# A change to a kernel

A Trainium2 kernel in raw Bass. Each change is traced through the code before it is run; then its result is given, and at the end why.

## The inputs

From the reference program:

~~~python
D_MODEL = 1024
BATCH = 1
SEQ = 512
DEPTH = 1
CHUNK = 64
N_META = 16
Q_BLOCK = 128
HEAD_DIM = 64
N_HEADS_FOX = 8
N_HEADS_SB = 8
WIDTH_FOX = N_HEADS_FOX * HEAD_DIM
WIDTH_SB = N_HEADS_SB * HEAD_DIM
D_FF = 2816
CONV_WIDTH = 3
EPS = 1e-6
SPLIT_SIZES = (WIDTH_FOX, WIDTH_FOX, WIDTH_FOX, N_HEADS_FOX,
               WIDTH_SB, WIDTH_SB, WIDTH_SB, D_MODEL, D_MODEL)
PROJ_WIDTH = sum(SPLIT_SIZES)
SPLIT_POINTS = tuple(sum(SPLIT_SIZES[:i + 1]) for i in range(len(SPLIT_SIZES) - 1))
GRID_W = 64
ATTN_HEADS = 8
ATTN_KV_HEADS = 2
ATTN_HEAD_DIM = 64
ATTN_WIDTH = ATTN_HEADS * ATTN_HEAD_DIM
KV_WIDTH = ATTN_KV_HEADS * ATTN_HEAD_DIM
ROPE_THETA = 10000.0
MLSTM_HEADS = 4
MLSTM_HEAD_DIM = 128
MLSTM_WIDTH = MLSTM_HEADS * MLSTM_HEAD_DIM
MLSTM_CHUNK = 64
CONV_WIDTH_2 = 5
N_GATES = 4 * MLSTM_HEADS
FORGET_BIAS_LO = 3.0
FORGET_BIAS_HI = 6.0
MIX_WIDTH = ATTN_WIDTH + MLSTM_WIDTH
IN_PROJ_WIDTH = ATTN_WIDTH + 2 * KV_WIDTH + 4 * MLSTM_WIDTH + N_GATES
def setup_inputs(seed=0):
    out = dict(first_inputs(seed))
    for name, value in second_inputs(seed + 1).items():
        if name != "x":
            out[name + "_2"] = value
    return out
def setup_inputs(seed=0):
    import zlib
    import numpy as np
    out = dict(_drawn_inputs(seed))
    spreads = {}
    factors = {'conv_b': 3.401,
     'b_ada_2': 2.848,
     'norm_mix_g_2': 8.0,
     'q_norm_g_2': 8.0,
     'k_norm_g_2': 8.0,
     'conv_b_2': 200.0,
     'mlstm_norm_g_2': 32.52,
     'norm_ffn_g_2': 6.052,
     'final_norm_g_2': 22.935}
    for name, (base, spread) in spreads.items():
        noise = np.random.default_rng([zlib.crc32(name.encode()), seed]).standard_normal(out[name].shape)
        drawn = base * np.exp(spread * noise) if base else spread * noise
        out[name] = jnp.asarray(drawn.astype(out[name].dtype))
    for name, factor in factors.items():
        out[name] = (out[name] * factor).astype(out[name].dtype)
    return out
~~~

## The kernel

This version passes the check below. Parts that the changes do not touch are left out, as marked.

~~~python
from contextlib import ExitStack
import numpy as np
import concourse.bass as bass
from concourse import mybir
F = mybir.dt.float32
R = mybir.dt.float32r
ALU = mybir.AluOpType
ACT = mybir.ActivationFunctionType
AX = mybir.AxisListType
P = 128
T1 = 528
Q0 = 12
TQ = T1 - Q0
# ... lines 14 to 19 stand in the diff
             ("gb", 1), ("mg", 4))
VEC = {}
_at = 0
for _n, _w in VEC_PARTS:
# ... lines 24 to 48 stand in the diff
for _i in range(4):
    _chunk(("wout", _i), 2048)
for _i in range(22):
    _chunk(("up", _i), 2048)
for _i in range(22):
    _chunk(("down", _i), 1024)
for _i in range(96):
    _chunk(("ada", _i), 512)
for _n, _c in (("q2", 1), ("kq", 1), ("qk2", 4), ("o2", 2)):
    for _i in range(_c):
        _chunk((_n, _i), 2048)
for _n in ("wo2a", "wo2b"):
    for _i in range(4):
        _chunk((_n, _i), 1024)
_chunk(("q3", 0), 1024)
for _i in range(4):
    _chunk(("v5", _i), 1288)
_chunk(("gt2", 0), 1024)
for _i in range(22):
# ... lines 68 to 74 stand in the diff
ORDER += [("gb", 0), ("gb", 1), ("wob", 0), ("gb", 2), ("wob", 1), ("gb", 3), ("wob", 2), ("wob", 3)]
ORDER += [("wout", _i) for _i in range(4)] + [("up", _i) for _i in range(22)] + [("down", _i) for _i in range(22)]
ORDER += [("q2", 0), ("kq", 0), ("q3", 0), ("v5", 0), ("v5", 1), ("gt2", 0), ("o2", 0), ("o2", 1)]
ORDER += [("qk2", _i) for _i in range(4)] + [("v5", 2), ("v5", 3)] + [("wo2a", _i) for _i in range(4)]
ORDER += [("wo2b", _i) for _i in range(4)] + [("gu2", _i) for _i in range(22)] + [("down2", _i) for _i in range(22)]
AT = {c: n for n, c in enumerate(ORDER)}
FILL_B = []
for _p in range(4):
# ... lines 83 to 89 stand in the diff
                   ("mm_y", 2, [("woa", _i) for _i in range(4)] + [("wob", _i) for _i in range(4)]), ("mm_wout", 2, [("wout", _i) for _i in range(4)]),
                   ("mm_up", 2, [("up", _i) for _i in range(22)]), ("mm_v5", 4, [("v5", _i) for _i in range(2)]),
                   ("mm_cv", 2, [("qk2", _i) for _i in range(4)]), ("mm_o2", 2, [("o2", _i) for _i in range(2)]),
                   ("mm_w2a", 2, [("wo2a", _i) for _i in range(4)]), ("mm_w2b", 2, [("wo2b", _i) for _i in range(4)]),
                   ("mm_gu", 2, [("gu2", _i) for _i in range(22)])):
    for _i, _c in enumerate(_l):
        USED[_c] = (_s, _n * (_i + 1))
for _i, _c in enumerate(("va", "vb")):
    USED[_c, 0], USED[_c, 1] = ("mm_v", 9 * _i + 4), ("mm_v", 9 * _i + 9)
# ... lines 99 to 113 left out
W_OFF = {}
for _i in range(2):
    _n = AT["down2", _i]
    _free = [max(fast_left(4 * (_n % 2) + _o + _z) for _z in range(2)) for _o in range(3)]
    W_OFF[_n] = 512 * _free.index(min(_free))
# ... lines 119 to 126 left out
for _d, _n in enumerate(("down", "down2")):
    for _i in range(22):
        USED[_n, _i] = ("mm_dn", dn_count(_d, _i // 11, _i % 11, 3 if _i % 11 == 10 else 1))
# ... lines 130 to 141 left out
    name, c, i, parts = FILL_A[f]
# ... lines 143 to 153 left out
for _g in range(2):
    for _c in range(11):
        _n = ((2, 2) + (1,) * 9, (2,) * 5 + (1,) * 3 + (0,) * 3)[_g][_c]
# ... lines 157 to 181 left out
def halves(ap):
    return ap.rearrange("p (a n) -> p a n", a=2)
def span(d, i):
    return (128 * i, T2) if d == 0 else (0, 128 * i + 128)
def build(nc, W, XT, VECS, CONS, ROPE, OUT):
    with ExitStack() as ctx:
        S = {n: ctx.enter_context(nc.semaphore(n)) for n in SEMS + DMA_SEMS}
        count = [0]
        def sb(st, shape, dt=F, side=None):
            count[0] += 1
# ... lines 192 to 207 stand in the diff
        h = sb(ctx, [P, 8, T1])
        modc = sb(ctx, [P, 48])
        gm1 = sb(ctx, [P, 8])
        gm2 = sb(ctx, [P, 8])
        bcol = vec[:, VEC["g0"]:VEC["g0"] + 4]
        condc = vec[:, VEC["c2"]:VEC["c2"] + 8]
        rst = sb(ctx, [P, T1])
# ... lines 215 to 217 left out
        xnh = sb(b1, [P, 8, T1], R)
        xnl = sb(b1, [P, 8, T1], R)
        oa = sb(b1, [P, 8, T1], R)
        oah, oal = oa[:, 0:4, :], oa[:, 4:8, :]
        s_x, s_fox, s_b, s_foxw = ExitStack(), ExitStack(), ExitStack(), ExitStack()
        xuh, xul = sb(s_x, [P, 8, T1], R, side="right"), oa
        s_x.close()
        qkb = sb(s_b, [P, 8, T1], side="right")
        vb = sb(s_b, [P, 5, 512], side="right")
        qka = sb(s_fox, [P, 8, T1])
        va = sb(s_fox, [P, 5, 512])
# ... lines 229 to 234 stand in the diff
        s_foxw.close()
        s_fox.close()
        s_sb, s_m1 = ExitStack(), ExitStack()
# ... lines 238 to 241 left out
        kq = [sb(s_sb, [P, 2, T2]) for _ in range(2)]
        kt = sb(s_sb, [P, 2, T2])
# ... lines 244 to 269 left out
        for _i in range(2):
# ... lines 271 to 349 left out
        cf, cu, cs = sq[0][0:8, :], sq[1][0:8, :], tmp[0][0:8, :]
        QT, QB = (4, 0, 1, 2, 3), (0, 1, 2, 3, 5)
        WB = (0, 1, 2, 3, 4, 5, 6, 0)
        units = [(hd, d, q, (q if d == 0 else 3 - q)) for hd in range(4) for d in range(2) for q in range(4)]
        def bank(b, n, rows=slice(0, P), off=0):
            return psf[rows, 512 * b + off:512 * b + off + n]
        def pair(b, w, off=0):
# ... lines 357 to 361 left out
        def heads_of(g):
            b = 3 + 2 * (g % 2)
            return ps[:, b:b + 2, 0:258].rearrange("p b (j c) -> p b j c", j=2)
        def four(ap):
# ... lines 366 to 376 stand in the diff
            return x[:, n % 2, 1024 * z:1024 * z + 1024]
        def norm_acc(i):
            return (tmp[1] if i in (2, 4) else rst)[:, 0:NORM_N[i]]
# ... lines 380 to 385 left out
        block = ctx.enter_context(nc.Block())
        @block.sync
        def _(sp_):
            def weights(n):
                at, width = W_AT[ORDER[n]]
                if n >= 2:
                    sp_.wait_ge(S["w_hi"], split_count(n - 2))
# ... lines 393 to 399 stand in the diff
                if n == 0:
                    sp_.wait_ge(S["o_hi"], 6)
                    sp_.wait_ge(S["o_lo"], 6)
                if n == 48:
                    sp_.wait_ge(S["rs_b"], 8)
                if n >= 3:
                    sp_.wait_ge(S["a_acc"], n - 2)
                sp_.dma_start(raw(n)[:, :], W[128 * at:128 * (at + width)].rearrange("(p n) -> p n", p=128)
                              ).then_inc(S[f"d_ro{n % 3}"], 16)
            sp_.dma_start(vec[:, :], VECS).then_inc(S["d_vec"], 16)
            at = W_AT[ORDER[0]][0]
            for k in range(8):
                if k % 2 == 0:
                    c = slice(256 * k, 256 * k + 512)
# ... lines 414 to 420 stand in the diff
                if n % 2 == 0 and n > 0:
                    weights(AT["ga", 0] + n // 2 + 1)
                for a in ada_to(n, 18):
                    ada(a)
            for n in range(AT["ga", 0] + 10, AT["up", 0] + 2):
                weights(n)
# ... lines 427 to 436 left out
            for t in range(4):
                sp_.wait_ge(S["ev_dn_a"], 5 + t)
                sp_.dma_start(OUT[t][:, 0:512], aG[:, 2 * t, :]).then_inc(S["d_out"], 16)
                sp_.wait_ge(S["out_s"], t + 1)
                sp_.dma_start(OUT[t][:, 512:1024], aG[:, 2 * t + 1, :]).then_inc(S["d_out"], 16)
            sp_.wait_ge(S["d_out"], 128)
        @block.gpsimd
        def _(po):
            def rstd(i, n):
                po.wait_ge(S["eps"], i + 1)
# ... lines 447 to 463 left out
            rstd(5, 4)
            rstd(6, 4)
# ... lines 466 to 475 stand in the diff
                return pe.matmul(out, wl, xh, start=False, stop=last)
            def tile(w, i, m, kt, xh, xl, c0, parts, b, xl_need=None):
                for q, n in enumerate(parts):
                    a = c0 + sum(parts[:q])
                    for k in range(kt):
                        c = slice(128 * i, 128 * i + m)
                        if xl_need is not None and q == 0:
                            pe.wait_ge(S[xl_need[0]], xl_need[1] + k + 1)
                        ins = three(bank(b + q, n, slice(0, m)), w[0][:, k, c], w[1][:, k, c], xh[:, k, a:a + n],
                                    xl[:, k, a:a + n], k == 0, k == kt - 1)
                return ins
            def wide_tiles(w, xh, xl, c0, parts, bs, xl_base, done):
                for k in range(8):
                    if xl_base is not None:
                        pe.wait_ge(S["xl"], xl_base + k + 1)
                    for i, b in enumerate(bs):
                        for q, n in enumerate(parts):
                            a = c0 + sum(parts[:q])
                            c = slice(128 * i, 128 * i + 128)
                            ins = three(bank(b + q, n), w[0][:, k, c], w[1][:, k, c], xh[:, k, a:a + n],
                                        xl[:, k, a:a + n], k == 0, k == 7)
                        if k == 7:
# ... lines 498 to 504 stand in the diff
                    pe.matmul(out, x1, w[1][:, k, :], start=False, stop=False)
                    ins = pe.matmul(out, x2, w[0][:, k, :], start=False, stop=(k == 7))
                return ins
            def by_groups(b, off, src, a, rhs, n, first):
                for g in range(4):
                    ins = pe.matmul(bank(b, n, slice(32 * g, 32 * g + 32), off=off), src[:, a + 32 * g:a + 32 * g + 32], rhs,
                                    start=first, stop=True, skip_group_check=True)
# ... lines 512 to 521 left out
            def norm_sums(i, b, off=0):
                n = NORM_N[i]
                pe.wait_ge(S["sum"], SUM0[i + 1])
                col_stat(norm_acc(i), n, b, True, C("o1024")[:, 0:1], off).then_inc(S["col"], 1)
            def norm_sum_of(i, b, k, off=0):
                n = NORM_N[i]
                pe.wait_ge(S["sq"], 8 * i + k + 1)
                col_stat(sq[k % 2][:, 0:n], n, b, k == 0, C("o1024")[:, 0:1], off).then_inc(S["col"], 1)
# ... lines 530 to 537 left out
            H2 = (264, 264)
            w = (whi[:, 0, :].rearrange("p (k c) -> p k c", k=8), wlo[:, 0, :].rearrange("p (k c) -> p k c", k=8))
            for k in range(8):
                if k % 2 == 0:
                    pe.wait_ge(S["w_lo"], k // 2 + 1)
                pe.wait_ge(S["xl"], k + 1)
# ... lines 544 to 550 left out
            def qk_tile(g, w, parts=(0, 1)):
                if g < 8:
                    if g >= 4:
                        pe.wait_ge(S["ev_qk_d"], g - 3)
                    tile(w, g % 2, 128, 8, xuh, xul, 0, H2, (2, 0, 4, 6)[g % 4]).then_inc(S["mm_qk"], 1)
                else:
                    if g >= 10:
                        pe.wait_ge(S["ev_qk_a"] if g % 2 else S["ev_qk_d"], g // 2 - 4 if g % 2 else 4 + g // 2)
                    for q in parts:
                        ins = tile(w, g % 2, 128, 8, xnh, xnl, 264 * q, H2[q:q + 1], 2 * (g % 2) + q)
                    if 1 in parts:
# ... lines 562 to 568 stand in the diff
            spread_aside(T1).then_inc(S["spr"], 1)
            qk_tile(3, w)
            for n in range(2, 4):
# ... lines 572 to 591 stand in the diff
                name = ("va", "vb")[pair]
                if i in (0, 5):
                    w = weights(AT[name, i // 5], 8)
                if i >= 4:
                    e = i - 4
                    pe.wait_ge(S["ev_v_a" if e % 2 else "ev_v_d"], 4 * pair + e // 2 + 1 if e % 2 else
                               6 * pair + (1, 2, 4)[e // 2])
                if i == 4:
# ... lines 600 to 606 stand in the diff
                    pe.wait_ge(S["ev_qk_d"], 8)
                    pe.wait_ge(S["f_d"], 4)
                    pe.wait_ge(S["cst"], 9)
                else:
                    pe.wait_ge(S["fx_ex"], fox_exps(n - 1))
                if n < 2:
                    for a, w in ((0, 512), (512, 16)):
                        for z in range(4):
                            hh = 4 * n + z
                            rows = slice(64 * (hh % 2), 64 * (hh % 2) + 64)
# ... lines 617 to 622 left out
                else:
                    p, t = divmod(n - 2, 4)
                    L = 128 * t + 128
                    for x in range(2):
                        rows = slice(64 * x, 64 * x + 64)
                        pe.matmul(bank(4 + x, L), qka[rows, p, 128 * t:128 * t + 128], qka[rows, 4 + p, 0:L], start=True,
                                  stop=False)
                    for x in range(2):
                        pe.matmul(bank(4 + x, L), selr[:, 2 * p + x:2 * p + x + 1].to_broadcast([P, P]), ct[:, 0:L],
                                  start=False, stop=True)
                        ins = pe.matmul(bank(4 + x, P, off=128 * t), idr[:, :], mr_tos[:, :], start=False, stop=True,
                                        skip_group_check=True)
# ... lines 635 to 649 left out
            def last_values(v, n, b, heads=range(4)):
                for j in range(5):
                    kj = min(128, T1 - 128 * j)
                    for z2 in range(heads[0] // 2, heads[-1] // 2 + 1):
                        for g in range(4):
                            z = 2 * z2 + g // 2
                            f, a = 64 * (4 * n + z) + 32 * (g % 2), 128 * (j % 4) + 32 * z
                            ins = pe.matmul(bank(7, 32, slice(32 * g, 32 * g + 32), off=32 * z2), v[0:kj, j, f:f + 32],
                                            b[0:kj, j // 4, a:a + 32], start=(j == 0 and z2 == heads[0] // 2), stop=(j == 4),
                                            skip_group_check=True)
                return ins
            def fox_values(n):
                pe.wait_ge(S["fx_pa"], n + 1)
                pe.wait_ge(S["fx_pd"], n + 1)
                if n == 0:
                    pe.wait_ge(S["ev_v_a"], 4)
                    pe.wait_ge(S["ev_v_d"], 6)
# ... lines 667 to 709 left out
            def sb_scores(n):
# ... lines 711 to 720 left out
                if n < 2:
                    for a, m in ((0, 512), (512, 16)):
                        for z in range(4):
                            hh = 4 * n + z
                            rows = slice(64 * (hh % 2), 64 * (hh % 2) + 64)
# ... lines 726 to 729 left out
                else:
                    p, t = divmod(n - 2, 4)
                    L = 128 * t + 128
                    for x in range(2):
                        rows = slice(64 * x, 64 * x + 64)
                        pe.matmul(bank(b + x, L), qkb[rows, p, 128 * t:128 * t + 128], qkb[rows, 4 + p, 0:L], start=True,
                                  stop=True)
                    for x in range(2):
                        ins = pe.matmul(bank(b + x, P, off=128 * t), idr[:, :], mr_s[:, :], start=False, stop=True,
                                        skip_group_check=True)
# ... lines 740 to 778 left out
                    ins = by_groups(b, col + j, acc_of(g), 128 * j, C("one")[:, 0:1], 1, True)
# ... lines 780 to 973 left out
            for j in range(4):
                ins = pe.matmul(bank(6, 1, off=j), srow[:, 128 * j:128 * j + 128], C("one", 2), start=(j == 0), stop=True,
                                skip_group_check=True)
# ... lines 977 to 982 left out
                    ins = by_groups(6, 8 * n + 2 * t, r_sq[n % 3], 128 * t, C("hsel"), 2, t == 0)
# ... lines 984 to 1000 left out
            def gqa_scores(u):
# ... lines 1002 to 1012 left out
                for x in range(2):
                    rows = slice(64 * x, 64 * x + 64)
# ... lines 1015 to 1116 left out
            tile(w2, 1, 128, 8, xmh, xml, 0, (T2,), 3).then_inc(S["mm_q2"], 1)
# ... lines 1118 to 1120 left out
            tile(w, 0, 128, 8, hnh, hnl, 0, (T2,), 5, ("xl", 32)).then_inc(S["mm_q2"], 1)
# ... lines 1122 to 1258 left out
            for c in range(1, FAST):
                w = weights(AT["gu2", c], 8)
                def plain(i, k):
                    c0 = slice(128 * i, 128 * i + 128)
                    for q, (xh, xl) in enumerate(((b11h, b11l), (b12h, b12l))):
                        if k < 4:
                            xh, xl = xh[:, k, :], xl[:, k, :]
                        else:
                            xh, xl = (x[:, k - 4, 256 * q:256 * q + 256] for x in (b2xh, b2xl))
# ... lines 1268 to 1270 left out
                if c == 1:
                    pe.wait_ge(S["ev_w2b"], 8)
                    for k in range(8):
                        pe.wait_ge(S["xl"], 49 + k)
# ... lines 1275 to 1278 left out
                        if k == 1:
                            pe.wait_ge(S["cst"], 14)
# ... lines 1281 to 1293 left out
            def fast_product(f, b):
                x, y = fast_banks(f)
                out, xh, xl = ((bank(y, 256, off=256), b11h[:, :, :], b11l[:, :, :]),
# ... lines 1297 to 1302 left out
                pe.wait_ge(S["w_lo"], split_count(FAST0 + f - 1) + FAST_PART[b] + 1)
# ... lines 1304 to 1307 left out
                if f == 0 and b in (2, 3, 5, 6):
                    pe.wait_ge(S["xl"], {2: 57, 3: 58, 6: 59, 5: 60}[b])
                at = 512 * fast_place(f, b)
# ... lines 1311 to 1342 left out
            pe.wait_ge(S["eps"], 7)
            turn_out(range(4, 8), (1,))
        EXPLN = "natural_log_exp_and_others"
        ROOT = "sqrt_and_others"
        @block.scalar
        def _(ac):
# ... lines 1349 to 1360 stand in the diff
                    ac.wait_ge(S[f"d_w{n % 2}"], 16 * (n // 2 + 1))
                ac.activation(part_of(whi, n, z), part_of(wraw, n, z), ACT.Copy).then_inc(S["w_hi"], 1)
            def square(i, k, src, split_src=False):
# ... lines 1364 to 1372 left out
                elif k >= 3:
                    ac.wait_ge(S["sum"], SUM0[i] + k - 2)
                out = sq[k % 2][:, 0:n]
                ac.activation(halves(out) if split_src else out, src, ACT.Square).then_inc(S["sq"], 1)
            def eps(i, b, off=0):
# ... lines 1378 to 1380 left out
                ac.activation(rcol[:, 0:nc_], bank(b, nc_, off=off), ACT.Identity, bias=con[:, a:z]).then_inc(S["eps"], 1)
            def root(i, b):
# ... lines 1383 to 1385 left out
                ac.activation(rcol[:, 0:nc_], bank(b, nc_), ACT.Sqrt, bias=con[:, a:z]).then_inc(S["eps"], 1)
# ... lines 1387 to 1394 left out
            def apply_norm(a, n, shift, xh, k0=0, k1=8):
                for k in range(k0, k1):
# ... lines 1397 to 1399 left out
                    else:
                        ac.activation(xh[:, k, 0:n], tmp[k % 2][:, 0:n], ACT.Identity, bias=shift(k)).then_inc(S["xh"], 1)
            for k in range(8):
                ac.dma_start(h[:, k, :], XT[k]).then_inc(S[f"d_h{k}"], 16)
            for k in range(8):
                if k % 2 == 0:
                    c = slice(256 * k, 256 * k + 512)
                    ac.wait_ge(S[FIRST_W[k // 2]], 16)
                    ac.activation(whi[:, 0, c], wraw[:, 0, c], ACT.Copy).then_inc(S["w_hi"], 1)
# ... lines 1409 to 1411 left out
                ac.activation(xuh[:, k, :], h[:, k, :], ACT.Copy, scale=V("g0", k)).then_inc(S["xh"], 1)
            square(0, 0, h[:, 0, :])
            square(0, 1, h[:, 1, :])
# ... lines 1415 to 1421 stand in the diff
            ac.activation(idr[:, :], C("id"), ACT.Copy).then_inc(S["cst"], 1)
            split(2)
            apply_norm(0, T1, None, xnh, 0, 4)
            split(3)
            apply_norm(0, T1, None, xnh, 4, 8)
            ac.activation(mr_s[:, :], C("b_s"), ACT.Copy).then_inc(S["cst"], 1)
            ac.activation(mr_tos[:, :], C("b_tos"), ACT.Copy).then_inc(S["cst"], 1)
            ac.activation(mr_s32[:, :], C("b_s32"), ACT.Copy).then_inc(S["cst"], 1)
            ac.activation(mr_l32[:, :], C("b_l32"), ACT.Copy).then_inc(S["cst"], 1)
            ac.activation(selr[:, :], C("sel2"), ACT.Copy).then_inc(S["cst"], 1)
            ac.activation(sel4[:, :].rearrange("p (a n) -> p a n", a=8), C("sel2").unsqueeze(2).to_broadcast([P, 8, 32]),
                          ACT.Copy).then_inc(S["cst"], 1)
            ac.activation(condc, V("c2", 0, 8), ACT.Silu).then_inc(S["cst"], 1)
            split(4)
            def evac_qk(g):
# ... lines 1437 to 1439 left out
                ac.activation(halves(qkb[:, g - 8, :]), pair(2, 264), ACT.Copy, scale=0.125 if g < 12 else 1.0
                              ).then_inc(S["ev_qk_a"], 1)
            def evac_v(pair, i):
                if i % 2 == 0:
# ... lines 1444 to 1470 stand in the diff
                    ac.wait_ge(S["fx_tr"], 2 * n - 2)
                b = fxb[n % 2]
                if n < 2:
                    ac.activation(b[:, :, :].rearrange("p a n -> p (a n)")[:, 0:T1], bank(4, T1), ACT.Exp,
                                  bias=fxmn[:, n:n + 1], scale=-1.0, accum_out=fxrs[:, n:n + 1]).then_inc(S["fx_ex"], 1)
# ... lines 1476 to 1520 left out
            def sb_sigmoids(n):
# ... lines 1522 to 1531 left out
                ac.activation(dst[1], src, ACT.Sigmoid, scale=-1.0).then_inc(S["k_sg"], 1)
                ac.activation(dst[0], src, ACT.Sigmoid).then_inc(S["k_sg"], 1)
            def sb_turned(n):
# ... lines 1535 to 1537 left out
                ac.activation(kt[:, 0, 0:L], bank(6, L), ACT.Copy).then_inc(S["k_ta"], 1)
# ... lines 1539 to 1692 left out
            def gqa_exp(u):
                p, t = divmod(u, 4)
                ac.wait_ge(S["gq_mx"], 2 * u + 2)
                for x in range(2):
# ... lines 1697 to 1699 left out
                    ac.activation(gqb[u % 2][:, x, :], bank(score_banks(u) + x, T2), ACT.Exp, bias=gqmn[:, c:c + 1],
                                  scale=rcq[:, r:r + 1], accum_out=gqrs[:, c:c + 1]).then_inc(S["gq_ex"], 1)
# ... lines 1702 to 1739 left out
            def prep(hd, piece):
                if piece < 4:
# ... lines 1742 to 1746 left out
                    ac.activation(S_[hd % 2][:, piece, :], bank(0 if hd else (4, 5, 3, 4)[piece], T2), ACT.Copy,
                                  scale=P ** -0.5).then_inc(S["ev_s"], 1)
# ... lines 1749 to 1913 left out
            def high(f, part):
# ... lines 1915 to 1925 left out
                for r in runs:
                    at, a = 512 * fast_place(f, r[0]), 512 * (r[0] - bs[0])
                    ins = ac.activation(wfh[:, at:at + 512 * len(r)], src[:, a:a + 512 * len(r)], ACT.Copy)
                ins.then_inc(S["w_hi"], 1)
# ... lines 1930 to 1934 left out
            ac.activation(fcol, bank(4, 2), ACT.Copy).then_inc(S["cst"], 1)
            split(AT["gu2", 2])
            ac.wait_ge(S["rs_a"], 17)
            ac.activation(gs[0], gs[0], ACT.Silu, bias=fcol[:, 0:1]).then_inc(S["gu_s"], 1)
# ... lines 1939 to 1977 left out
            for c in range(22):
# ... lines 1979 to 1982 left out
                if c % 11 == 10:
                    for m in range(4):
# ... lines 1985 to 1987 left out
                        ac.activation(xg[:, b, :], X(b), ACT.Copy, scale=V("fg", b)).then_inc(S["xs"], 1)
# ... lines 1989 to 1991 left out
            for t in range(4):
                ac.wait_ge(S["spr"], TURNED[2 * t])
                ac.activation(aG[:, 2 * t, :], bank(2 * t, 512), ACT.Copy, scale=rcol[:, t:t + 1]).then_inc(S["ev_dn_a"], 1)
        @block.vector
        def _(dv):
# ... lines 1997 to 2007 stand in the diff
                    dv.wait_ge(S["sum"], SUM0[i] + k - 1)
                dv.wait_ge(S["sq"], 8 * i + k + 1)
                dv.tensor_tensor(norm_acc(i), norm_acc(i), sq[k % 2][:, 0:n], ALU.add).then_inc(S["sum"], 1)
            def split_part(n, z):
                dv.wait_ge(S["w_hi"], split_count(n) - 1 + z)
                dv.tensor_tensor(part_of(wlo, n, z), part_of(wraw, n, z), part_of(whi, n, z).bitcast(F), ALU.subtract
                                 ).then_inc(S["w_lo"], 1)
            def norm_tiles(a, norm, n, src, gain, shift, xh, xl, k0=0, k1=8):
                def low(k):
                    dv.wait_ge(S["xh"], XH0[a] + k + 1)
                    if shift is None:
                        dv.tensor_tensor(xl[:, k, 0:n], tmp[k % 2][:, 0:n], xh[:, k, 0:n].bitcast(F), ALU.subtract
                                         ).then_inc(S["xl"], 1)
                    else:
                        dv.scalar_tensor_tensor(out=xl[:, k, 0:n], in0=tmp[k % 2][:, 0:n], scalar=shift(k),
                                                in1=xh[:, k, 0:n].bitcast(F), op0=ALU.add, op1=ALU.subtract
                                                ).then_inc(S["xl"], 1)
                dv.wait_ge(S["rst"], norm + 1)
                for k in range(k0, k1):
                    if k >= 2:
                        dv.wait_ge(S["xl"], XH0[a] + k - 1)
# ... lines 2029 to 2034 left out
            for k in range(8):
                if k % 2 == 0:
                    c = slice(256 * k, 256 * k + 512)
                    dv.wait_ge(S["w_hi"], k // 2 + 1)
                    dv.tensor_tensor(wlo[:, 0, c], wraw[:, 0, c], whi[:, 0, c].bitcast(F), ALU.subtract
                                     ).then_inc(S["w_lo"], 1)
                dv.wait_ge(S["xh"], k + 1)
                dv.scalar_tensor_tensor(out=xul[:, k, :], in0=h[:, k, :], scalar=V("g0", k),
                                        in1=xuh[:, k, :].bitcast(F), op0=ALU.mult, op1=ALU.subtract
                                        ).then_inc(S["xl"], 1)
# ... lines 2045 to 2057 left out
            def norm0(k0, k1):
                norm_tiles(0, 0, T1, lambda k: h[:, k, :], lambda k: V("g0", k), None, xnh, xnl, k0, k1)
            def evac_v(pair, i):
                if i % 2:
                    return
# ... lines 2063 to 2073 stand in the diff
            evac_qk(1)
            split(2)
            norm0(0, 4)
            evac_qk(2)
            evac_qk(3)
            split(3)
            norm0(4, 8)
            evac_qk(4)
# ... lines 2082 to 2104 stand in the diff
                    dv.tensor_reduce(fxmn[:, n:n + 1], bank(4, T1), AX.X, ALU.min).then_inc(S["fx_mx"], 1)
                else:
                    dv.tensor_reduce(fxmn[:, 2 * n:2 * n + 2], pair(4, 128 * ((n - 2) % 4) + 128), AX.X, ALU.min
# ... lines 2108 to 2125 left out
            def fox_out(n):
                if n < 2:
                    dv.wait_ge(S["o_hi"], n + 1)
                    dv.tensor_tensor(oal[:, 2 * n:2 * n + 2, T2:T1],
                                     bank(7, 64).rearrange("p (a n) -> p a n", a=2)[:, :, 16:32],
                                     oah[:, 2 * n:2 * n + 2, T2:T1].bitcast(F), ALU.subtract).then_inc(S["o_lo"], 1)
# ... lines 2132 to 2155 left out
            def sb_weights(n):
                p, q = kp[n % 2], kq[n % 2]
                dv.wait_ge(S["k_sg"], 2 * n + 1)
                if n < 2:
                    p, q = (b[:, :, :].rearrange("p a n -> p (a n)") for b in (p, q))
                    dv.tensor_tensor_scan(q[:, 0:T1][:, ::-1], q[:, 0:T1][:, ::-1], q[:, 0:T1][:, ::-1], 1.0, ALU.mult,
                                          ALU.bypass).then_inc(S["k_sc"], 1)
                    dv.wait_ge(S["k_sg"], 2 * n + 2)
                    dv.wait_ge(S["k_sc"], n + 1)
                    dv.tensor_tensor(p[:, 0:T1 - 1], p[:, 0:T1 - 1], q[:, 1:T1], ALU.mult).then_inc(S["k_am"], 1)
# ... lines 2166 to 2174 left out
            def sb_turned(n):
                dv.wait_ge(S["k_pv"], n)
                dv.wait_ge(S["k_tr"], 2 * n + 2)
                if n < 2:
                    dv.tensor_copy(kt[0:16, 1, 0:P], bank(6, P, slice(0, 16))).then_inc(S["k_td"], 1)
                else:
                    L = 128 * ((n - 2) % 4) + 128
                    dv.tensor_copy(kt[:, 1, 0:L], bank(6, L)).then_inc(S["k_td"], 1)
# ... lines 2183 to 2254 left out
            dv.tensor_tensor(u1l, wraw[:, n % 2, 0:CH], u1h.bitcast(F), ALU.subtract).then_inc(S["w_lo"], 1)
# ... lines 2256 to 2276 left out
            dv.tensor_tensor(shr[:, :, 1], modc[:, 0:8], shr[:, :, 0].bitcast(F), ALU.subtract).then_inc(S["cst"], 1)
# ... lines 2278 to 2375 left out
            def rope_tile(n):
                x, at, g = qk2[:, QT[n], :], 0 if n == 0 else 2, "kg" if n == 0 else "qg"
# ... lines 2378 to 2668 left out
                dv.tensor_tensor(tls[i][:, :, :], tfs[i], ths[i][:, :, :].bitcast(F), ALU.subtract).then_inc(S["xl"], 1)
# ... lines 2670 to 2681 left out
            def low(f, part):
# ... lines 2683 to 2687 left out
                for r in runs:
                    at, a = 512 * fast_place(f, r[0]), 512 * (r[0] - bs[0])
# ... lines 2690 to 2714 left out
            dv.wait_ge(S["cst"], 15)
# ... lines 2716 to 2777 left out
def _cols(w, kt, c):
    k, n = w.shape
    return w.reshape(kt, 128, n // c, c).transpose(2, 1, 0, 3).reshape(n // c, -1)
# ... lines 2781 to 2785 left out
def _blocks(a, b):
    a, b = (x.reshape(8, 128, 22, 128).transpose(2, 1, 0, 3) for x in (a, b))
    return np.concatenate([a, b[:, :, 4:8], b[:, :, 0:4]], 2).reshape(22, -1)
def _vec(v):
    return v.reshape(-1, 128).T
# ... lines 2791 to 2800 stand in the diff
    parts["up"] = _pairs(i["w_up"][0][:, 0:2816], i["w_up"][0][:, 2816:5632])
    parts["down"] = _down(i["w_down"][0])
    parts["ada"] = i["w_ada_2"][0].reshape(8, 128, 12, 512).transpose(2, 0, 1, 3).reshape(96, -1)
    w = i["w_in_2"][0]
    parts["q2"] = _cols(w[:, 0:256], 8, 256)
    parts["kq"] = _cols(np.concatenate([w[:, 512:640], w[:, 256:384]], 1), 8, 256)
# ... lines 2807 to 2821 left out
    W = np.concatenate([parts[n][j] for (n, j), _ in W_CHUNKS])
# ... lines 2823 to 2901 left out
~~~

## The check

Each version is built for the chip and then run in the instruction-level simulator with its race detector on. The run must end, and the outputs must be finite and agree with the reference within bounds. A version can fail by a data race, a semaphore race, a deadlock, NaN or inf, wrong values, a read of memory that it has not written, or a refusal by the build. The simulator fills memory that was never written with NaN and refuses most reads of bytes that still belong to an earlier tile.

## Change 1, to the kernel above

~~~diff
--- before.py
+++ after.py
@@ -14,6 +14,7 @@
 T2 = 512
 CH = 2048
 NRAW = 2
+WPAD = 64
 BIG = 1.0e30
 VEC_PARTS = (("g0", 8), ("g1", 8), ("g2", 8), ("g3", 8), ("cw", 132), ("cb", 44), ("bf", 1), ("c2", 8),
              ("bada", 48), ("nm", 8), ("nf", 8), ("fg", 8), ("qg", 2), ("kg", 2), ("cw2", 40), ("cb2", 8),
@@ -24,25 +25,25 @@
     VEC[_n] = _at
     _at += _w
 NVEC = _at
-CON_PARTS = (("id", 128), ("o1024", 1), ("o128", 1), ("one", 1), ("b_gt", 128), ("b_lt", 128),
-             ("b_s", 128), ("b_tos", 128), ("perm", 128), ("b_s32", 32), ("hsel", 2), ("eps", 1),
-             ("sel2", 8), ("b_l32", 32))
+CON_PARTS = (("id", 128), ("o1024", 1), ("o128", 1), ("one", 1), ("b_gt", 128), ("b_lt", 128), ("perm", 128),
+             ("hsel", 2), ("eps", 1), ("sel2", 8), ("spare", 2),
+             ("b_s", 128), ("b_tos", 128), ("b_s32", 32), ("b_l32", 32))
 CON = {}
 _at = 0
 for _n, _w in CON_PARTS:
     CON[_n] = (_at, _at + _w)
     _at += _w
 NCON = _at
+NKEPT = CON["b_s"][0]
 W_CHUNKS = []
 W_AT = {}
 def _chunk(name, width):
     W_AT[name] = (sum(w for _, w in W_CHUNKS), width)
     W_CHUNKS.append((name, width))
-for _n in ("f",):
-    _chunk((_n, 0), 64)
+WIDE = 264
 for _n, _c in (("qa", 2), ("ka", 2), ("va", 2), ("qb", 2), ("kb", 2), ("vb", 2), ("ga", 4), ("gb", 4)):
     for _i in range(_c):
-        _chunk((_n, _i), 2048)
+        _chunk((_n, _i), 8 * WIDE if (_n, _i) == ("va", 0) else 2048)
 for _i in range(4):
     _chunk(("woa", _i), 1024)
     _chunk(("wob", _i), 1024)
@@ -68,7 +69,7 @@
     _chunk(("gu2", _i), 2048)
 for _i in range(22):
     _chunk(("down2", _i), 1024)
-ORDER = [("qa", 0), ("qa", 1), ("ka", 0), ("ka", 1), ("f", 0), ("va", 0), ("va", 1), ("qb", 0), ("qb", 1), ("kb", 0),
+ORDER = [("qa", 0), ("qa", 1), ("ka", 0), ("ka", 1), ("va", 0), ("va", 1), ("qb", 0), ("qb", 1), ("kb", 0),
          ("kb", 1), ("vb", 0), ("vb", 1)]
 for _p in range(4):
     ORDER += [("ga", _p), ("woa", _p)]
@@ -83,7 +84,7 @@
     FILL_B += [("gate", 2 * _p), ("gate", 2 * _p + 1), ("y", 2 * _p), ("y", 2 * _p + 1)]
 for _n, _p in (("gate", 4), ("gate", 5), ("y", 4), ("gate", 6), ("y", 5), ("gate", 7), ("y", 6), ("y", 7)):
     FILL_B += [(_n, 2 * _p), (_n, 2 * _p + 1)]
-USED = {("f", 0): ("mm_f", 1), ("gt2", 0): ("mm_gt", 1), ("q2", 0): ("mm_q2", 3), ("kq", 0): ("mm_q2", 7),
+USED = {("gt2", 0): ("mm_gt", 1), ("q2", 0): ("mm_q2", 3), ("kq", 0): ("mm_q2", 7),
         ("q3", 0): ("mm_q2", 8)}
 for _s, _n, _l in (("mm_qk", 2, [("qa", 0), ("qa", 1), ("ka", 0), ("ka", 1), ("qb", 0), ("qb", 1), ("kb", 0), ("kb", 1)]),
                    ("mm_gate", 2, [("ga", _i) for _i in range(4)] + [("gb", _i) for _i in range(4)]),
@@ -192,16 +193,15 @@
             return st.enter_context(nc.sbuf_tensor(f"t{count[0]}", shape, dt, side=side))
         ps = ctx.enter_context(nc.psum_tensor("ps", [P, 8, 512], F))
         psf = ps[:, :, :].rearrange("p b n -> p (b n)")
-        wraw = sb(ctx, [P, NRAW, CH])
-        whi = sb(ctx, [P, 2, CH], R)
-        wlo = sb(ctx, [P, 2, CH], R)
-        con = sb(ctx, [P, NCON])
+        wraw_w = sb(ctx, [P, WPAD + NRAW * CH])
+        whi_w = sb(ctx, [P, WPAD + 2 * CH], R)
+        wlo_w = sb(ctx, [P, WPAD + 2 * CH], R)
+        wraw, whi, wlo = (x[:, WPAD:WPAD + 2 * CH].rearrange("p (a n) -> p a n", a=2) for x in (wraw_w, whi_w, wlo_w))
+        con = sb(ctx, [P, NKEPT])
         vec = sb(ctx, [P, NVEC])
         idr = sb(ctx, [P, P], R)
         mr_s = sb(ctx, [P, P], R)
-        mr_tos = sb(ctx, [P, P], R)
         mr_s32 = sb(ctx, [P, 32], R)
-        mr_l32 = sb(ctx, [P, 32], R)
         selr = sb(ctx, [P, 8], R)
         rcol = sb(ctx, [P, 8])
         half = sb(ctx, [P, 8])
@@ -229,6 +229,10 @@
         ct = sb(s_fox, [P, T1], R)
         sel4 = sb(s_fox, [P, 256], R)
         xend = sb(s_fox, [P, 8, 16])
+        fv = sb(s_fox, [P, 5, 8])
+        con_f = sb(s_fox, [P, NCON - NKEPT])
+        mr_tos = sb(s_fox, [P, P], R)
+        mr_l32 = sb(s_fox, [P, 32], R)
         fxb = [sb(s_foxw, [P, 2, T2]) for _ in range(2)]
         fxt = [sb(s_foxw, [P, 2, T2]) for _ in range(2)]
         fxmn, fxrs, fxri = (sb(s_foxw, [P, 36]) for _ in range(3))
@@ -366,11 +370,19 @@
             return ap.rearrange("p (b j c) -> p b j c", b=2, j=2)
         def C(name, rows=P):
             a, b = CON[name]
-            return con[0:rows, a:b]
+            return con[0:rows, a:b] if a < NKEPT else con_f[0:rows, a - NKEPT:b - NKEPT]
         def V(name, i=0, n=1):
             return vec[:, VEC[name] + i:VEC[name] + i + n]
         def X(k):
             return h[:, k, 16:T1]
+        def block_of(x, n):
+            o = 0 if ORDER[n] == ("va", 0) else WPAD + CH * (n % 2)
+            return x[:, o:o + W_AT[ORDER[n]][1]]
+        def placed(x, n):
+            o = W_OFF.get(n, 0)
+            if o == 0:
+                return block_of(x, n)
+            return x[:, WPAD + CH * (n % 2) + o:WPAD + CH * (n % 2) + o + W_AT[ORDER[n]][1]]
         def part_of(x, n, z):
             if n == AT["kq", 0]:
                 return x[:, n % 2, :].rearrange("p (k c) -> p k c", k=8)[:, :, 128 * z:128 * z + 128]
@@ -393,7 +405,7 @@
                     sp_.wait_ge(S["w_lo"], split_count(n - 2))
                 if n >= 2 and ORDER[n - 2] in RAW_USED:
                     sp_.wait_ge(S["mm_v"], RAW_USED[ORDER[n - 2]])
-                sp_.dma_start(wraw[:, n % 2, 0:width], W[128 * at:128 * (at + width)].rearrange("(p n) -> p n", p=128)
+                sp_.dma_start(block_of(wraw_w, n), W[128 * at:128 * (at + width)].rearrange("(p n) -> p n", p=128)
                               ).then_inc(S[f"d_w{n % 2}"], 16)
             def ada(n):
                 at, width = W_AT[("ada", n)]
@@ -414,7 +426,8 @@
                     sp_.dma_start(wraw[:, 0, c], W[128 * at:128 * (at + CH)].rearrange("(p n) -> p n", p=128)[:, c]
                                   ).then_inc(S[FIRST_W[k // 2]], 16)
             weights(1)
-            sp_.dma_start(con[:, :], CONS).then_inc(S["d_con"], 16)
+            sp_.dma_start(con[:, :], CONS[:, 0:NKEPT]).then_inc(S["d_con"], 16)
+            sp_.dma_start(con_f[:, :], CONS[:, NKEPT:NCON]).then_inc(S["d_con"], 16)
             for n in range(2, AT["ga", 0] + 2):
                 weights(n)
             for n in range(18):
@@ -466,10 +479,9 @@
         @block.tensor
         def _(pe):
             def weights(n, kt, part=1):
-                width = W_AT[ORDER[n]][1]
                 pe.wait_ge(S["w_lo"], split_count(n) - 1 + part)
-                return (whi[:, n % 2, 0:width].rearrange("p (k c) -> p k c", k=kt),
-                        wlo[:, n % 2, 0:width].rearrange("p (k c) -> p k c", k=kt))
+                return (block_of(whi_w, n).rearrange("p (k c) -> p k c", k=kt),
+                        block_of(wlo_w, n).rearrange("p (k c) -> p k c", k=kt))
             def three(out, wh, wl, xh, xl, first, last):
                 pe.matmul(out, wh, xh, start=first, stop=False)
                 pe.matmul(out, wh, xl, start=False, stop=False)
@@ -498,7 +510,7 @@
                             ins.then_inc(done, 1)
             def tokens(w, t, ntok, m, b):
                 a0 = min(128 * t, ntok - m)
-                out = bank(b, 256, slice(0, m))
+                out = bank(b, w[0].shape[2], slice(0, m))
                 for k in range(8):
                     x1, x2 = xnh[:, k, a0:a0 + m], xnl[:, k, a0:a0 + m]
                     pe.matmul(out, x1, w[0][:, k, :], start=(k == 0), stop=False)
@@ -562,7 +574,7 @@
                         ins.then_inc(S["mm_qk"], 1)
             w = weights(1, 8)
             tile(w, 0, 128, 8, xuh, xul, 0, H2[:1], 4)
-            pe.wait_ge(S["d_con"], 16)
+            pe.wait_ge(S["d_con"], 32)
             norm_sums(0, 7, 264)
             tile(w, 0, 128, 8, xuh, xul, 264, H2[1:], 5).then_inc(S["mm_qk"], 1)
             pe.wait_ge(S["pow"], 1)
@@ -572,20 +584,23 @@
                 w = weights(n, 8)
                 qk_tile(2 * n, w)
                 qk_tile(2 * n + 1, w)
-            w = weights(AT["f", 0], 8)
             pe.wait_ge(S["xl"], 16)
             pe.wait_ge(S["ev_qk_d"], 7)
-            tile(w, 0, 8, 8, xnh, xnl, 0, H2, 4).then_inc(S["mm_f"], 1)
             def v_ends(name):
                 pe.wait_ge(S["f_d"], 1)
                 for n in (AT[name, 0], AT[name, 1]):
                     pe.wait_ge(S[f"d_w{n % 2}"], 16 * (n // 2 + 1))
                 for k in range(8):
                     for g in range(4):
-                        at = 256 * k + 128 * (g % 2)
+                        n = AT[name, g // 2]
+                        at = W_AT[ORDER[n]][1] // 8 * k + 128 * (g % 2)
                         ins = pe.matmul(bank(0, 128, slice(32 * g, 32 * g + 16)), xend[:, k, :],
-                                        wraw[:, AT[name, g // 2] % 2, at:at + 128], start=(k == 0), stop=(k == 7),
+                                        block_of(wraw_w, n)[:, at:at + 128], start=(k == 0), stop=(k == 7),
                                         skip_group_check=True)
+                    if name == "va":
+                        ins = pe.matmul(bank(0, 8, slice(0, 16), off=128), xend[:, k, :],
+                                        block_of(wraw_w, AT["va", 0])[:, WIDE * k + 256:WIDE * k + WIDE],
+                                        start=False, stop=(k == 7), skip_group_check=True)
                 ins.then_inc(S["mm_v"], 1)
             def v_step(pair, i):
                 nonlocal w
@@ -600,7 +615,16 @@
                     v_ends(name)
                 else:
                     tokens(w, i - i // 5 * 5, T1, P, i % 4).then_inc(S["mm_v"], 1)
+            def forget_turn():
+                pe.wait_ge(S["ev_v_d"], 4)
+                pe.wait_ge(S["ev_v_a"], 2)
+                for j in range(5):
+                    m = min(P, T1 - 128 * j)
+                    ins = pe.transpose(bank(4 + j // 4, m, slice(0, 8), off=128 * (j % 4)), fv[0:m, j, :], C("id", m)[:, 0:m])
+                ins.then_inc(S["mm_f"], 1)
             for i in range(9):
+                if i == 6:
+                    forget_turn()
                 v_step(0, i)
             def fox_scores(n):
                 if n == 0:
@@ -1349,12 +1373,10 @@
             def split(n):
                 if n >= len(ORDER):
                     return
-                width = W_AT[ORDER[n]][1]
                 if n >= 2:
                     ac.wait_ge(S[USED[ORDER[n - 2]][0]], USED[ORDER[n - 2]][1])
                 ac.wait_ge(S[f"d_w{n % 2}"], 16 * (n // 2 + 1))
-                o = W_OFF.get(n, 0)
-                ac.activation(whi[:, n % 2, o:o + width], wraw[:, n % 2, 0:width], ACT.Copy).then_inc(S["w_hi"], 1)
+                ac.activation(placed(whi_w, n), block_of(wraw_w, n), ACT.Copy).then_inc(S["w_hi"], 1)
             def split_part(n, z):
                 if z == 0:
                     ac.wait_ge(S[USED[ORDER[n - 2]][0]], USED[ORDER[n - 2]][1])
@@ -1415,7 +1437,7 @@
             split(1)
             for k in range(2, 8):
                 square(0, k, h[:, k, :])
-            ac.wait_ge(S["d_con"], 16)
+            ac.wait_ge(S["d_con"], 32)
             eps(0, 7, 264)
             spread_aside(0)
             ac.activation(ct[:, :], con[:, 0:T1], ACT.Copy, scale=0.0).then_inc(S["cst"], 1)
@@ -1444,27 +1466,29 @@
                     return
                 t, col = i - i // 5 * 5, 256 * (i // 5)
                 ac.wait_ge(S["mm_v"], 9 * pair + i + 1)
+                if pair == 0 and i < 4:
+                    ac.activation(fv[:, i, :], bank(i, 8, off=256), ACT.Copy)
                 ac.activation((va, vb)[pair][:, t, col:col + 256], bank(i % 4, 256), ACT.Copy).then_inc(S["ev_v_a"], 1)
-            split(AT["f", 0] + 1)
-            ac.wait_ge(S["sum"], 7)
-            ac.wait_ge(S["mm_f"], 1)
-            ac.activation(halves(cf), ps[0:8, 4:6, 0:264], ACT.Identity, bias=V("bf")[0:8, :]).then_inc(S["f_a"], 1)
             ac.preload_act_table_set(EXPLN)
-            ac.wait_ge(S["xl"], 16)
-            ac.wait_ge(S["f_a"], 1)
-            ac.activation(cs, cf, ACT.Abs).then_inc(S["f_a"], 1)
-            ac.wait_ge(S["f_a"], 2)
-            ac.activation(cs, cs, ACT.Exp, scale=-1.0).then_inc(S["f_a"], 1)
-            ac.wait_ge(S["f_a"], 3)
-            ac.activation(cu, cs, ACT.Ln, bias=1.0).then_inc(S["f_a"], 1)
-            ac.wait_ge(S["cst"], 1)
-            ac.wait_ge(S["f_d"], 3)
-            ac.activation(ct[0:8, :], cs, ACT.Copy).then_inc(S["f_a"], 1)
             split(AT["va", 0] + 1)
             for i in range(9):
                 if i == 5:
                     split(AT["va", 1] + 1)
                 evac_v(0, i)
+                if i == 5:
+                    ac.wait_ge(S["sum"], 7)
+                    ac.wait_ge(S["mm_f"], 1)
+                    ac.activation(cf, bank(4, T1, slice(0, 8)), ACT.Identity, bias=V("bf")[0:8, :]).then_inc(S["f_a"], 1)
+                    ac.wait_ge(S["xl"], 16)
+                    ac.wait_ge(S["f_a"], 1)
+                    ac.activation(cs, cf, ACT.Abs).then_inc(S["f_a"], 1)
+                    ac.wait_ge(S["f_a"], 2)
+                    ac.activation(cs, cs, ACT.Exp, scale=-1.0).then_inc(S["f_a"], 1)
+                    ac.wait_ge(S["f_a"], 3)
+                    ac.activation(cu, cs, ACT.Ln, bias=1.0).then_inc(S["f_a"], 1)
+            ac.wait_ge(S["cst"], 1)
+            ac.wait_ge(S["f_d"], 3)
+            ac.activation(ct[0:8, :], cs, ACT.Copy).then_inc(S["f_a"], 1)
             def fox_exp(n):
                 ac.wait_ge(S["fx_mx"], n + 1)
                 if n >= 2:
@@ -1997,11 +2021,9 @@
             def split(n):
                 if n >= len(ORDER):
                     return
-                width = W_AT[ORDER[n]][1]
                 dv.wait_ge(S["w_hi"], split_count(n))
-                o = W_OFF.get(n, 0)
-                dv.tensor_tensor(wlo[:, n % 2, o:o + width], wraw[:, n % 2, 0:width], whi[:, n % 2, o:o + width].bitcast(F),
-                                 ALU.subtract).then_inc(S["w_lo"], 1)
+                dv.tensor_tensor(placed(wlo_w, n), block_of(wraw_w, n), placed(whi_w, n).bitcast(F), ALU.subtract
+                                 ).then_inc(S["w_lo"], 1)
             def add(i, k):
                 n = NORM_N[i]
                 if k >= 2:
@@ -2063,11 +2085,15 @@
                 dst, t, col = (va, vb)[pair], i - i // 5 * 5, 256 * (i // 5)
                 dv.wait_ge(S["mm_v"], 9 * pair + i + 1)
                 if i == 4:
+                    if pair == 0:
+                        dv.tensor_copy(fv[0:16, 4, :], bank(0, 8, slice(0, 16), off=128))
                     for g in range(4):
                         ins = dv.tensor_copy(dst[0:16, 4, 128 * g:128 * g + 128], bank(0, 128, slice(32 * g, 32 * g + 16)))
                         if g % 2:
                             ins.then_inc(S["ev_v_d"], 1)
                 else:
+                    if pair == 0 and i < 4:
+                        dv.tensor_copy(fv[:, i, :], bank(i, 8, off=256))
                     dv.tensor_copy(dst[:, t, col:col + 256], bank(i % 4, 256)).then_inc(S["ev_v_d"], 1)
             dv.wait_ge(S["rst"], 1)
             evac_qk(0)
@@ -2082,23 +2108,23 @@
             split(4)
             evac_qk(5)
             evac_qk(6)
-            split(AT["f", 0] + 1)
+            split(AT["va", 0] + 1)
             evac_qk(7)
             dv.wait_ge(S["xl"], 16)
             dv.tensor_tensor(xend[:, :, :], xnh[:, :, T2:T1].bitcast(F), xnl[:, :, T2:T1].bitcast(F), ALU.add
                              ).then_inc(S["f_d"], 1)
-            dv.wait_ge(S["f_a"], 4)
-            dv.scalar_tensor_tensor(out=cf, in0=cf, scalar=0.0, in1=cu, op0=ALU.min, op1=ALU.subtract
-                                    ).then_inc(S["f_d"], 1)
-            dv.wait_ge(S["f_d"], 2)
-            dv.tensor_tensor_scan(cs, cf, cf, 0.0, ALU.add, ALU.bypass).then_inc(S["f_d"], 1)
-            dv.wait_ge(S["f_a"], 5)
-            dv.tensor_tensor(ct[32:40, :], cs, ct[0:8, :].bitcast(F), ALU.subtract).then_inc(S["f_d"], 1)
-            split(AT["va", 0] + 1)
             for i in range(9):
                 if i == 5:
                     split(AT["va", 1] + 1)
                 evac_v(0, i)
+                if i == 6:
+                    dv.wait_ge(S["f_a"], 4)
+                    dv.scalar_tensor_tensor(out=cf, in0=cf, scalar=0.0, in1=cu, op0=ALU.min, op1=ALU.subtract
+                                            ).then_inc(S["f_d"], 1)
+                    dv.wait_ge(S["f_d"], 2)
+                    dv.tensor_tensor_scan(cs, cf, cf, 0.0, ALU.add, ALU.bypass).then_inc(S["f_d"], 1)
+                    dv.wait_ge(S["f_a"], 5)
+                    dv.tensor_tensor(ct[32:40, :], cs, ct[0:8, :].bitcast(F), ALU.subtract).then_inc(S["f_d"], 1)
             def fox_least(n):
                 dv.wait_ge(S["fx_sc"], n + 1)
                 if n < 2:
@@ -2791,10 +2817,10 @@
 def lay_out(i):
     w = i["w_in"][0]
     parts = {}
-    parts["f"] = _cols(w[:, 1536:1544], 8, 8)
     for n, a, b in (("qa", 0, 512), ("ka", 512, 1024), ("va", 1024, 1536), ("qb", 1544, 2056), ("kb", 2056, 2568),
                     ("vb", 2568, 3080), ("ga", 3080, 4104), ("gb", 4104, 5128)):
         parts[n] = _cols(w[:, a:b], 8, 256)
+    parts["va"] = [_cols(np.concatenate([w[:, 1024:1280], w[:, 1536:1544]], 1), 8, WIDE)[0], parts["va"][1]]
     parts["woa"] = _cols(i["w_o_fox"][0], 4, 256)
     parts["wob"] = _cols(i["w_o_sb"][0], 4, 256)
     parts["wout"] = _cols(i["w_out"][0], 8, 256)
~~~

### Trace

1. The hunks in order.
- `WPAD = 64`; constants reordered, `NKEPT` = start of `b_s`.
- Chunk `("f", 0)` removed; `("va", 0)` becomes 8·264 = 2112 wide; `ORDER` and `USED` lose `f`.
- `wraw_w`, `whi_w`, `wlo_w` gain 64 columns in front; `con` shrinks; `fv`, `con_f`, `mr_tos`, `mr_l32` go into `s_fox`.
- `C` picks `con` or `con_f`; new `block_of`, `placed`.
- Sync: weight DMA through `block_of`; two constant DMAs on `d_con`.
- PE: `weights`, `tokens` width, `d_con` 32, `f` tile removed, `v_ends` extra matmul, `forget_turn` (banks 4, 5; `mm_f`).
- ScalarE: `split`, `d_con` 32, `fv` copy, forget chain moved into the loop at `i == 5`, `ct[0:8]` copy after the loop.
- VectorE: `split`, `fv` copies, `split(AT["va", 0] + 1)` moved up, forget chain moved into the loop at `i == 6`.
- Host layout of `va`.

2. Constants. `NKEPT` = 128+1+1+1+128+128+128+2+1+8+2 = 528. `con[:, 0:T1]` with `T1 = 528` fits exactly. `con_f` holds 128+128+32+32 = 320 columns; `C("b_s")` has a = 528, not below `NKEPT`, so it reads `con_f[:, 0:128]`. Both DMAs add 16; the printed PE and ScalarE waits ask for the full 32, so both have landed. Readers of `d_con` on VectorE or GpSimd are not printed.

3. Weight slots. New indices: `va0` = 4, `va1` = 5, `qb0` = 6, `qb1` = 7. `block_of` for n = 4 gives columns 0:2112; slot 0 is 64:2112, slot 1 is 2112:4160. The wide block covers the pad and slot 0, and stops where slot 1 starts. The DMA for n = 4 waits on `w_hi`/`w_lo` of n = 2, which used slot 0. ScalarE `split(4)` waits `USED[ka0]` before writing `whi_w[0:2112]`. The host chunk is `_cols(..., 8, 264)[0]`, 8·128·264 values, matching `128 * width`. Every later chunk changes parity; `W_OFF` and `part_of` are computed from `n % 2`, and lines 99 to 113 and 119 to 126 are left out.

4. `tokens` and `v_ends`. For `va0` the output is `bank(b, 264, ...)`, within 512 columns; columns 256:264 are the forget logits. `i` = 0..3 writes banks 0..3. In `v_ends`, k = 0: four `start=True` matmuls on quadrants 0..3 of bank 0, then the new matmul with `start=False` on columns 128:136, partitions 0:16. The Trainium skill, page PSUM, states that a first matmul clears the written bits of the whole bank on the quadrants it writes, and a later one overwrites where the bit is clear. The g = 0 matmul cleared quadrant 0, so k = 0 overwrites the `tokens` leftovers and k = 1..7 add. The `mm_v` increment now sits on this last matmul; the page also states that matmuls complete in program order, so the count 5 covers all of them.

5. `fv` writes and `forget_turn`. `ev_v_d` for pair 0: i = 0 gives 1, i = 2 gives 2, i = 4 gives 3 and 4, i = 6 gives 5, i = 8 gives 6, agreeing with `ev_v_d >= 6` in `fox_values`. `ev_v_a`: i = 1, 3, 5, 7 give 1..4. `forget_turn` waits `ev_v_d >= 4`, `ev_v_a >= 2`, covering i = 0, 2, 4 and i = 1, 3. The `fv` copies carry no increment; each precedes an incrementing copy on its own strict FIFO queue, and whether the later increment counts as their completion is a possible race, set aside for ranking. j = 0..3 write bank 4, partitions 0:8; j = 4 has m = 16 and writes bank 5, columns 0:16. `bank(4, T1, slice(0, 8))` reads flat columns 2048:2576, exactly those. Banks 4, 5 last held `qk_tile(6)`, released by `ev_qk_d >= 7`.

6. Are the splits counted consistently? ScalarE: `split(4)` is `va0`; the removed `split(AT["f", 0] + 1)` went, `split(5)` stays before the loop, `split(6)` at i = 5. VectorE: `split(4)`, `split(5)`, `split(6)` at i = 5. `split(6)` waits `USED[va0]` = `mm_v >= 4`, met after PE i = 3. Each chunk is split once on each engine.

7. PE through the value loop, pair 0. i = 4 waits `ev_v_d >= 1` and `f_d >= 1` (`xend`, written before VectorE's loop). i = 5 waits `ev_v_a >= 1`. Before i = 6 comes `forget_turn`, `mm_f` = 1. i = 6 (e = 2) waits `ev_v_d >= 2`; i = 7 (e = 3) `ev_v_a >= 2`; i = 8 (e = 4) `ev_v_d >= 4`. All are met by evacuations up to i = 4, so PE reaches `mm_v` = 9 and goes to `fox_scores(0)`.

8. ScalarE through its loop. i = 5: `evac_v` after `mm_v >= 6`, then `mm_f >= 1`, and four activations bring `f_a` to 4. i = 7 evacuates after `mm_v >= 8`. After the loop: `ac.wait_ge(S["f_d"], 3)`, then the `ct[0:8, :]` copy gives `f_a` = 5.

9. Does VectorE at i = 6 wait on something ScalarE cannot give? VectorE does `evac_v(0, 6)` (`ev_v_d` = 5), waits `f_a >= 4` (met in step 8), writes `cf` (`f_d` = 2), scans (`f_d` = 3), then waits `f_a >= 5`. ScalarE between its i = 5 block and that copy needs only `mm_v >= 8`, `cst >= 1` and `f_d >= 3`. PE gives `mm_v` = 8 without VectorE's i = 8. So `f_a` reaches 5, `f_d` reaches 4, VectorE does i = 8, `ev_v_d` = 6. No cycle forms. `fox_scores(0)` overwrites banks 4, 5 only after `f_d >= 4`, which follows ScalarE's read of them.

10. Next splits. Does `qb1` (n = 7) get split? Before the change `split(AT["va", 1] + 1)` was also `qb0`, and later splits are left out; those written relative to `AT` keep their chunk. The DMA for n = 6 and 7 waits `RAW_USED` on `mm_v`, which protects `v_ends`' reads of `wraw_w` if its value is 5; that table is left out.

11. Lifetimes and space. `mr_tos`, `mr_l32`, `con_f`, `fv` live in `s_fox`; `con_f` is read only in the early ScalarE copies after `d_con >= 32`. The printed use of `mr_tos` is `fox_scores`; the use of `mr_l32` is not printed. Persistent space changes by +768 (pads) −1272 (`con`: 846 to 528 columns) −512 −128 = −1144 bytes; `s_fox` grows by 160+1280+512+128 = 2080, net +936 in that phase. The total cannot be formed.

12. Bank sharing in the new reads. ScalarE reads banks 1, 3 and 4, 5; VectorE banks 0, 2. The transposes write banks 4, 5 while evacuations touch 0..3. `pe.transpose` takes fp32 `fv` and `C("id", m)[:, 0:m]` in SBUF and writes fp32 to PSUM at partition 0, legal for TensorE. `cf` (`sq[0]`) is written after `sum >= 7`; `cs` (`tmp[0]`) after `xl >= 16`, as before the move.

13. Weighing. No printed line gives a certain fault: indices fit, counts agree, no wait cycle appears. The riskiest new accesses are the transposes' reads of `fv`, closed by `pe.wait_ge(S["ev_v_d"], 4)` and `pe.wait_ge(S["ev_v_a"], 2)` through the copies that follow them, and the reuse of banks 4, 5, closed by `f_d >= 4`. What remains possible is a race on the `fv` copies, or an effect of the parity change in code left out. The version is expected to pass.

Verdict before the run: it passes the check (chance of passing: 66 in 100).

### Result

The version passed the check.

## Why change 1 passed

A near version deadlocked:

~~~text
DeadlockException: Deadlock detected!
simulate(): machine quiescent with 19 timeline(s) still parked — deadlock:
  core 0 I-12546: parked on SemWait { wait: SyncWait { sync_type: semaphore, id: 117, ant_name: Some("mm_f"), wait_mode: sem_ge_imm, wait_value: Some(1), wait_reg: None }, receive_overhead_ns: 8 }
  core 0 I-1331: parked on SemWait { wait: SyncWait { sync_type: semaphore, id: 122, ant_name: Some("ev_v_d"), wait_mode: sem_ge_imm, wait_value: Some(6), wait_reg: None }, receive_overhead_ns: 12 }
[cut]
~~~

From that version to this one:

~~~diff
--- before.py
+++ after.py
@@ -617,5 +617,5 @@
                     tokens(w, i - i // 5 * 5, T1, P, i % 4).then_inc(S["mm_v"], 1)
             def forget_turn():
-                pe.wait_ge(S["ev_v_d"], 6)
+                pe.wait_ge(S["ev_v_d"], 4)
                 pe.wait_ge(S["ev_v_a"], 2)
                 for j in range(5):
~~~

The tightest place is the wait at the head of `forget_turn`, which the PE runs before `v_step(0, 6)`. The rule comes from the code: a PE wait placed there can only ask for counts that VectorE reaches from steps up to i = 5.

For pair 0, `ev_v_d` counts 1 at i = 0, 2 at i = 2, 3 and 4 at i = 4, 5 at i = 6, 6 at i = 8. `pe.wait_ge(S["ev_v_d"], 4)` is reachable and covers VectorE's copies into `fv` at i = 0, 2, 4; `ev_v_a >= 2` covers i = 1, 3.

The near version waited for 6. Count 5 needs `evac_v(0, 6)`, which waits `mm_v >= 7`, raised only by `v_step(0, 6)` behind the blocked wait. The message fits: I-1331 is parked on `ev_v_d >= 6`, likely this wait, since the equal wait in `fox_values` lies later on the PE queue and is met once the loop ends. I-12546 is parked on `mm_f >= 1`, likely ScalarE's wait at `i == 5`, as `forget_turn` never increments it. Such a cycle would hang a chip too (not run).

The trace in hindsight. The forecast was right. Steps 5 and 7 decided it: the `ev_v_d` count showed 4 reachable before i = 6 and covering the `fv` writes; step 9 cleared the `f_a`/`f_d` chain. 

Step 10 rested on left-out lines (later splits, `RAW_USED`), step 3 on unseen parity code, step 11 on the unseen use of `mr_l32` and an unformed space total. The pass settles these for the check: the build found room and the values agreed. The race detector accepted the `fv` copies that carry no increment; completion order on a chip was not run.

To carry over. When a new step with a cross-engine wait is inserted in the middle of an engine's loop, list the semaphore's value trip by trip and check that the awaited count covers the needed writes yet is reachable without any later trip of the waiting engine.
